# A change to a kernel

A Trainium2 kernel in Tile for eight cores. Each change is traced through the code before it is run; then its result is given, and at the end why.

## The inputs

From the reference program:

~~~python
D_MODEL = 2048
BATCH = 1
SEQ = 256
DEPTH = 2
N_META = 16
D_INNER = 2 * D_MODEL
SSM_HEAD_DIM = 64
SSM_HEADS = D_INNER // SSM_HEAD_DIM
SSM_GROUPS = 8
SSM_STATE = 128
CONV_WIDTH = 4
CHUNK = 128
CONV_DIM = D_INNER + 2 * SSM_GROUPS * SSM_STATE
ATTN_HEADS = 16
ATTN_KV_HEADS = 4
ATTN_HEAD_DIM = 128
ATTN_WIDTH = ATTN_HEADS * ATTN_HEAD_DIM
KV_WIDTH = ATTN_KV_HEADS * ATTN_HEAD_DIM
IDX_HEADS = 16
IDX_DIM = 64
TOPK_MAX = 256
Q_BLOCK = 128
ROPE_THETA = 500000.0
ROPE_FRACTION = 4
EPS = 1e-6
IN_WIDTHS = (
    D_INNER,
    CONV_DIM,
    SSM_HEADS,
    ATTN_WIDTH,
    KV_WIDTH,
    KV_WIDTH,
    ATTN_WIDTH,
    IDX_HEADS * IDX_DIM,
    IDX_DIM,
    IDX_HEADS,
    D_MODEL,
    D_MODEL,
)
N_IN = 20624
kernel_name = "hybrid_ssd_dsa_gated_trunk"
_drawn_inputs = setup_float32
def setup_float32(seed: int = 0) -> dict:
    key = jax.random.key(0)
    ks = jax.random.split(key, 16)
    f32 = jnp.float32
    def normal(k, shape, scale):
        return jax.random.normal(k, shape, f32) * scale
    dt0 = jnp.exp(jax.random.uniform(ks[6], (DEPTH, SSM_HEADS), f32, np.log(1e-3), np.log(1e-1)))
    return {
        "x": normal(ks[0], (BATCH, SEQ, D_MODEL), 1.0),
        "meta_tokens": normal(ks[1], (N_META, D_MODEL), 1.0),
        "norm_w": 1.0 + normal(ks[2], (DEPTH, D_MODEL), 0.02),
        "w_in": normal(ks[3], (DEPTH, D_MODEL, N_IN), D_MODEL ** -0.5),
        "conv_w": normal(ks[4], (DEPTH, CONV_WIDTH, CONV_DIM), CONV_WIDTH ** -0.5),
        "conv_b": normal(ks[5], (DEPTH, CONV_DIM), 0.02),
        "dt_bias": dt0 + jnp.log(-jnp.expm1(-dt0)),
        "a_log": jnp.log(jax.random.uniform(ks[7], (DEPTH, SSM_HEADS), f32, 1.0, 16.0)),
        "d_skip": 1.0 + normal(ks[8], (DEPTH, SSM_HEADS), 0.02),
        "ssm_norm_w": 1.0 + normal(ks[9], (DEPTH, D_INNER), 0.02),
        "w_ssm_out": normal(ks[10], (DEPTH, D_INNER, D_MODEL), D_INNER ** -0.5),
        "q_norm_w": 1.0 + normal(ks[11], (DEPTH, ATTN_HEAD_DIM), 0.02),
        "k_norm_w": 1.0 + normal(ks[12], (DEPTH, ATTN_HEAD_DIM), 0.02),
        "idx_k_norm_w": 1.0 + normal(ks[13], (DEPTH, IDX_DIM), 0.02),
        "w_attn_out": normal(ks[14], (DEPTH, ATTN_WIDTH, D_MODEL), ATTN_WIDTH ** -0.5),
        "w_out": normal(ks[15], (DEPTH, D_MODEL, D_MODEL), D_MODEL ** -0.5),
    }
def setup_float32(seed=0):
    import zlib
    import numpy as np
    out = dict(_drawn_inputs(seed))
    spreads = {}
    factors = {'conv_b': 2.826,
     'd_skip': 5.564,
     'ssm_norm_w': 3.879,
     'q_norm_w': 8.0,
     'k_norm_w': 8.0,
     'idx_k_norm_w': 6.458}
    for name, (base, spread) in spreads.items():
        noise = np.random.default_rng([zlib.crc32(name.encode()), seed]).standard_normal(out[name].shape)
        drawn = base * np.exp(spread * noise) if base else spread * noise
        out[name] = __import__('jax').numpy.asarray(drawn.astype(out[name].dtype))
    for name, factor in factors.items():
        out[name] = (out[name] * factor).astype(out[name].dtype)
    return out
def setup_inputs():
    return {k: jnp.asarray(v).astype(jnp.bfloat16) for k, v in setup_float32(0).items()}
~~~

## The kernel

This version passes the check below. Parts that the changes do not touch are left out, as marked.

~~~python
import numpy as np
import ml_dtypes
from concourse import mybir
import concourse.bass as bass
F32, F16, BF = mybir.dt.float32, mybir.dt.float16, mybir.dt.bfloat16
AF = mybir.ActivationFunctionType
OP = mybir.AluOpType
AX = mybir.AxisListType
GROUP = [list(range(8))]
T, D, NM = 272, 2048, 16
EPS = 1e-6
NEG = -1.0e30
C_Z, C_X, C_B, C_C, C_DT = 0, 4096, 8192, 9216, 10240
C_Q, C_K, C_V, C_ZA = 10304, 12352, 12864, 13376
C_IQ, C_IK, C_IW, C_GS, C_GA = 15424, 16448, 16512, 16528, 18576
STILES = ((0, 128), (128, 72), (200, 72))
LOFF = (0, 272, 416)
TAGS = {"za": "za_ao", "ao": "za_ao", "x0": "x_so", "so0": "x_so", "x1": "x_so1", "so1": "x_so1", "bc": "bc_wo", "wo": "bc_wo"}
QBLK = ((0, 72, 72), (64, 104, 200), (168, 104, 272))
LW = 488
HALVES = (((0, 128), (128, 144)), ((16, 128), (144, 128)))
I32 = mybir.dt.int32
def input_shard_spec():
    return {}
# ... lines 25 to 41 left out
def _tables():
# ... lines 43 to 77 left out
    def pack(d, dt):
        offs, o = {}, 0
        for k, v in d.items():
            offs[k] = (o, o + v.shape[1])
            o += v.shape[1]
        return np.concatenate([np.asarray(v, np.float32) for v in d.values()], axis=1).astype(dt), offs
    f32["mk"] = np.tile(np.array([[1.0, 0.0]], np.float32), (128, 1))
# ... lines 85 to 91 left out
def kernel(tc, ins, outs):
    nc = tc.nc
    PE, V, A, G, S = nc.tensor, nc.vector, nc.scalar, nc.gpsimd, nc.sync
# ... lines 95 to 107 left out
    with ExitStack() as es:
# ... lines 109 to 112 left out
        tw = es.enter_context(tc.sbuf_pool(name="tw", bufs=5))
# ... lines 114 to 119 left out
        idb = cst.tile([128, 128], BF, name="idb")
        xtt = ap.tile([128, 3, D], BF, name="xtt", tag="gA")
        xt = [xtt[:, i, :] for i in range(3)]
        x2 = ins["x"][0]
        actw = cst.tile([1, 1], F32, name="actw")
# ... lines 125 to 127 left out
        A.dma_start(out=xt[2][0:72, :], in_=x2[184:256, :])
        S.dma_start(out=xt[0][16:128, :], in_=x2[0:112, :])
        A.dma_start(out=idb[:], in_=did[:, :])
        S.dma_start(out=xt[1][0:72, :], in_=x2[112:184, :])
        warm = pm.tile([128, 128], F32, name="warm", tag="p")
        zb = cst.tile([128, 128], BF, name="zb")
        V.memset(zb[:], 0.0)
        def keep_warm(warm, n):
            for _ in range(n):
                PE.matmul(warm[:], lhsT=zb[:], rhs=zb[:], start=True, stop=True)
        keep_warm(warm, 72)
        P_CX, P_BX, P_CB, P_CC, P_NS, P_SN, P_Q, P_K, P_I, P_DS, NP_ = 0, 16, 20, 25, 30, 32, 36, 37, 38, 39, 43
        def load_params(l, queues):
            rows = cst.tile([64, 128], BF, name=f"rows{l}")
            V.memset(rows[:], 0.0)
            dd = cst.tile([8, 2], BF, name=f"dd{l}")
            n = 0
            def pd(dst, src):
                nonlocal n
                q, r = queues[n % len(queues)]
                n += 1
                q.dma_start(out=dst, in_=src(r))
            row = lambda o, m, w=128: rows[o:o + m, 0:w]
            pd(row(P_I, 1, 64), lambda r: ins["idx_k_norm_w"][l:l + 1, :])
            pd(dd[:, 0:1], lambda r: ins["dt_bias"][l][bass.ds(r * 8, 8)].rearrange("(p o) -> p o", o=1))
            pd(dd[:, 1:2], lambda r: ins["a_log"][l][bass.ds(r * 8, 8)].rearrange("(p o) -> p o", o=1))
            pd(row(P_Q, 1), lambda r: ins["q_norm_w"][l:l + 1, :])
            pd(row(P_K, 1), lambda r: ins["k_norm_w"][l:l + 1, :])
            pd(row(P_CB, 4), lambda r: ins["conv_w"][l][:, bass.ds(r * 128 + 4096, 128)])
            pd(row(P_CC, 4), lambda r: ins["conv_w"][l][:, bass.ds(r * 128 + 5120, 128)])
            pd(row(P_CB + 4, 1), lambda r: ins["conv_b"][l:l + 1, bass.ds(r * 128 + 4096, 128)])
            pd(row(P_CC + 4, 1), lambda r: ins["conv_b"][l:l + 1, bass.ds(r * 128 + 5120, 128)])
            for j in range(4):
                pd(row(P_CX + 4 * j, 4), lambda r: ins["conv_w"][l][j, bass.ds(r * 512, 512)].rearrange("(k p) -> k p", p=128))
            pd(row(P_BX, 4), lambda r: ins["conv_b"][l][bass.ds(r * 512, 512)].rearrange("(k p) -> k p", p=128))
            pd(row(P_SN, 4), lambda r: ins["ssm_norm_w"][l][bass.ds(r * 512, 512)].rearrange("(k p) -> k p", p=128))
            pd(rows[P_DS:P_DS + 4, :].rearrange("j (h e) -> j h e", h=2), lambda r: ins["d_skip"][l][bass.ds(r * 8, 8)].rearrange("(j h) -> j h", h=2).unsqueeze(2).to_broadcast([4, 2, 64]))
            if l:
                pd(row(P_NS, 2), lambda r: ins["norm_w"][l][bass.ds(r * 256, 256)].rearrange("(k p) -> k p", p=128))
            pr = cst.tile([128, NP_], F32, name=f"prm{l}")
            dx = cst.tile([8, 2], F32, name=f"dx{l}")
            return rows, dd, pr, dx
        def finish_params(rows, dd, pr, dx):
            pp = pq.tile([128, 64], BF, name="prps", tag="y", bufs=1)
            PE.transpose(pp[:], rows[:], idb[0:64, 0:64])
            V.tensor_copy(out=pr[:], in_=pp[:, 0:NP_])
            V.tensor_scalar(pr[:, P_CX:P_NS], pp[:, P_CX:P_NS], 0.5, None, OP.mult)
            V.tensor_scalar(pr[:, P_K:P_K + 1], pr[:, P_K:P_K + 1], k32("mk")[:, 0:1], k32("mk")[:, 1:2], OP.mult, OP.add)
            V.tensor_copy(out=dx[:, 0:1], in_=dd[:, 0:1])
            A.activation(dx[:, 1:2], dd[:, 1:2], AF.Exp)
            V.tensor_scalar(dx[:, 1:2], dx[:, 1:2], -1.0, None, OP.mult)
        nrow = cst.tile([16, 128], BF, name="nrow")
        A.dma_start(out=nrow[:], in_=ins["norm_w"][0].rearrange("(k p) -> k p", p=128))
        nw0 = cst.tile([128, 16], F32, name="nw0")
        W = [{}, {}]
        flight, started = [], []
        seen = cst.tile([1, 128], BF, name="seen")
        nseen = [0]
        def throttle():
            if started and len(flight) > 2:
                S.dma_start(out=seen[:, nseen[0]:nseen[0] + 1], in_=flight.pop(0))
                nseen[0] += 1
        def wtile(name, ncol, kt=16):
            return wp.tile([128, kt, ncol], BF, name=f"w_{name}", tag=TAGS.get(name, name))
        def load_in(l, names, part=None):
            wi = ins["w_in"][l].rearrange("(k p) n -> p k n", p=128)
            spec = {
                "a": (74, [(0, 64, C_IK), (64, 8, pid * 8 + C_DT), (72, 2, pid * 2 + C_IW)]),
                "iq": (128, [(0, 128, pid * 128 + C_IQ)]),
                "q": (256, [(0, 256, pid * 256 + C_Q)]),
                "kv": (128, [(0, 128, kvc + C_K)]),
                "x0": (256, [(0, 256, pid * 512 + C_X)]),
                "x1": (256, [(0, 256, pid * 512 + 256 + C_X)]),
                "bc": (256, [(0, 128, pid * 128 + C_B), (128, 128, pid * 128 + C_C)]),
                "z0": (256, [(0, 256, pid * 512 + C_Z)]),
                "z1": (256, [(0, 256, pid * 512 + 256 + C_Z)]),
                "za": (256, [(0, 256, pid * 256 + C_ZA)]),
                "gs": (256, [(0, 256, pid * 256 + C_GS)]),
                "ga": (256, [(0, 256, pid * 256 + C_GA)]),
            }
            for name in names:
                ncol, parts = spec[name]
                t = W[l][name] if part else wtile(name, ncol)
                nk = 8 if part is not None or started and ncol == 256 else 16
                for k0 in range(0, 16, nk) if part is None else (8 * part,):
                    throttle()
                    for o, n, src in parts:
                        S.dma_start(out=t[:, k0:k0 + nk, o:o + n], in_=wi[:, k0:k0 + nk, src:src + n] if isinstance(src, int) else wi[:, k0:k0 + nk, bass.ds(src, n)])
                    if ncol == 256:
                        flight.append(t[0:1, k0, 0:1])
                W[l][name] = t
        def load_out(l, names):
            for name in names:
                key, r0 = {"ao": ("w_attn_out", 0), "so0": ("w_ssm_out", 0), "so1": ("w_ssm_out", 16), "wo": ("w_out", 0)}[name]
                t = wtile(name, 256)
                for k0 in (0, 8):
                    throttle()
                    S.dma_start(out=t[:, k0:k0 + 8, :], in_=ins[key][l].rearrange("(k p) n -> p k n", p=128)[:, r0 + k0:r0 + k0 + 8, bass.ds(pid * 256, 256)])
                    flight.append(t[0:1, k0, 0:1])
                W[l][name] = t
        hold_t = cst.tile([1, 1], F32, name="hold_t")
        def hold(wt, ap_):
            G.tensor_tensor(hold_t[:], wt[0:1, 0, 0:1], ap_, OP.add)
        load_in(0, ["a"])
        p0 = load_params(0, [(G, gpid), (S, pid), (G, gpid), (A, apid), (G, gpid), (S, pid)])
        load_in(0, ["iq"])
        c16 = cst.tile([128, t16.shape[2]], F16, name="c16")
        S.dma_start(out=c16[:], in_=d16[bass.ds(par, 1), :, :].rearrange("o p f -> (o p) f"))
        c32 = cst.tile([128, t32.shape[2]], F32, name="c32")
        S.dma_start(out=c32[:], in_=d32[bass.ds(par, 1), :, :].rearrange("o p f -> (o p) f"))
        load_in(0, ["q", "kv"])
        visb = cst.tile([64, T // 2], F32, name="visb")
        S.dma_start(out=visb[:], in_=dvis[bass.ds(pid, 1), :, :].rearrange("o a s -> (o a) s"))
        load_in(0, ["bc", "x0"])
        flight.clear()
        started.append(1)
        cb = cst.tile([128, tb.shape[1]], BF, name="cb")
        S.dma_start(out=cb[:], in_=dbf[:, :])
        early = [wtile(n_, 256) for n_ in ("ga",)]
        for t_ in early:
            G.memset(t_[0:1, 0, 0:1], 0.0)
        def k32(n):
            return c32[:, o32[n][0]:o32[n][1]]
        def k16(n):
            return c16[:, o16[n][0]:o16[n][1]]
        def kb(n):
            return cb[:, ob[n][0]:ob[n][1]]
        sel = kb("sel").rearrange("p (h m) -> p h m", h=8)
        nhalf = cst.tile([128, 4], F32, name="nhalf")
        V.memset(nhalf[:], -0.5)
        one1 = cst.tile([128, 1], F32, name="one1")
        V.memset(one1[:], 1.0)
        oneb = cst.tile([128, 1], BF, name="oneb")
        V.memset(oneb[:], 1.0)
        one64 = cst.tile([128, 1], BF, name="one64")
        V.memset(one64[:], 0.0)
        V.memset(one64[0:64, :], 1.0)
        def rsqrt_steps(ss, n, m, scale, eps):
            x = ts_.tile([128, 16], F32, name="nx")
            y = ts_.tile([128, 16], F32, name="ny")
            t = ts_.tile([128, 16], F32, name="nt")
# ... lines 269 to 283 left out
        def prsqrt(ss, n, m, scale, eps, dt=F16):
            y = ts_.tile([128, 4], F32, name="py", bufs=4)
            o = ts_.tile([128, 4], dt, name="po", bufs=2)
            V.tensor_scalar(y[0:n, 0:m], ss, scale, eps, OP.mult, OP.add)
            G.tensor_tensor(o[0:n, 0:m], y[0:n, 0:m], nhalf[0:n, 0:m], OP.pow)
            return o
        def rowbcast(out, cols, tiles):
            for i, (s0, n) in tiles:
                for c_, col in enumerate(cols):
                    PE.matmul(out[:, s0:s0 + n], lhsT=col[0:n, i:i + 1].to_broadcast([n, 128]), rhs=id16[0:n, 0:n], start=(c_ == 0), stop=(c_ == len(cols) - 1))
        TT = tuple(enumerate(STILES))
        def allgather(dst, src, pattern):
            with tc.collective(replica_groups=GROUP, shared_outs=[dst], sems=1) as cc:
                (recv,) = cc.sems
                inc = cc.remote_dma_broadcast_einops(dst, src, remote_sem=recv, repeat=pattern)
                cc.wait_inc(recv, inc, acquire=[dst])
        xds = [ap.tile([128, 768], F16, name=f"xd{i}") for i in range(2)]
        stk = ap.tile([40, T], F32, name="stk")
        spl = ap.tile([96, T], BF, name="spl")
        for t_ in (stk, spl, *xds):
            V.memset(t_[:], 0.0)
        tokdt = ap.tile([128, 3, 40], F32, name="tokdt")
        V.memset(tokdt[:], NEG)
        cbt = ap.tile([128, LW], F16, name="cbt")
        V.memset(cbt[:], 0.0)
        ssx = ap.tile([128, 2, 3], F32, name="ssx")
        V.memset(ssx[:], 1.0)
        junk = ap.tile([128, D], F16, name="junk", tag="gD1")
        junk2 = ap.tile([128, D], F16, name="junk2", tag="gC")
        id16 = cst.tile([128, 128], F16, name="id16")
# ... lines 314 to 319 left out
        nps = pt.tile([128, 16], BF, name="nps", tag="t")
# ... lines 321 to 324 left out
        dg = ap.tile([128, 3, 128], F16, name="dg", tag="vtok")
        for i, (s0, n) in enumerate(STILES):
            V.tensor_scalar(dg[0:n, i, 0:n], id16[0:n, 0:n], rcol[0:n, i:i + 1], None, OP.mult)
        V.tensor_copy(out=nw0[:], in_=nps[:])
        hn = ap.tile([128, 16, T], F16, name="hn", tag="gB")
        ps_a0 = pm.tile([128, T], F32, name="p_a", tag="p")
        def mm_a(k):
            PE.matmul(ps_a0[0:74, :], lhsT=W[0]["a"][:, k, 0:74], rhs=hn[:, k, :], start=(k == 0), stop=(k == 15))
        for k in range(16):
            ps = (pt, pq)[k % 2].tile([128, T], F32, name="xps", tag="tq"[k % 2])
# ... lines 335 to 345 left out
        hs = ap.tile([128, 2, T], F32, name="hs")
        for l in range(2):
# ... lines 348 to 351 left out
            X = {}
            def pc(o, n=1, p=128):
                return prl[0:p, o:o + n]
            def mm(ps, wt, c0, m, nk=16, rhs=None, t0=0, t1=T):
                src = hn if rhs is None else rhs
                for k in range(nk):
                    PE.matmul(ps[0:m, t0:t1], lhsT=wt[:, k, c0:c0 + m], rhs=src[:, k, t0:t1], start=(k == 0), stop=(k == nk - 1))
            def proj(wt, c0, m, name, nk=16, rhs=None, t0=0, t1=T):
                ps = pm.tile([128, T], F32, name=name, tag="p")
                mm(ps, wt, c0, m, nk, rhs, t0, t1)
                return ps
            def rope_rest(x, rp, cos, sin, base=None):
                a = tw.tile([128, T], F16, name="ra", tag="h", bufs=4)
                V.tensor_mul(a[:], x[:] if base is None else base, cos)
                b = tw.tile([128, T], F16, name="rb", tag="h", bufs=4)
                V.tensor_mul(b[:], rp[:], sin)
                V.tensor_add(x[:], a[:], b[:])
            ik = ap.tile([128, T], F16, name="ik")
            ikw = ap.tile([74, T], F16, name="ikw")
            iwdt = ap.tile([10, T], F32, name="iwdt")
            iq = ap.tile([128, T], F16, name="iq")
            iwt = ap.tile([104, 2, 10], F32, name="iwt")
            part = ap.tile([104, 2, T], F32, name="part", tag="part")
            allp = ap.tile([104, 2, T], F32, name="allp")
            qk = ap.tile([128, 3, T], F16, name="qk")
            qr = ap.tile([96, T], F16, name="qr")
            rqs = ap.tile([104, 6], F32, name="rqs")
            rib = ap.tile([64, T // 2], F32, name="rib")
            vt = ap.tile([128, T], F16, name="vt")
            kvs = ap.tile([128, T], F16, name="kvs")
            kvg = ap.tile([128, 4, 2, T], F16, name="kvg", tag="gE")
            vtok = ap.tile([128, 3, 128], F16, name="vtok")
            sc = ap.tile([64, T // 2], F32, name="sc")
            cand = ap.tile([64, 64], F32, name="cand")
            cmin = ap.tile([32, 64], F32, name="cmin")
            thr = ap.tile([64, 1], F32, name="thr")
            wk = [ap.tile([64, T // 2], F32, name="wk0"), ap.tile([64, T // 2], F32, name="wk1")]
            selm = ap.tile([64, T // 2], BF, name="selm")
            maskg = ap.tile([104, 2, T], BF, name="maskg")
            xc = ap.tile([128, 6, T], F16, name="xc", tag="gD0")
            sz = ap.tile([128, 4, T], F16, name="sz", tag="ma")
            gg = ap.tile([128, 4, T], F16, name="gg", tag="gD1")
            g2 = ap.tile([128, 4, T], BF, name="g2")
            sza = ap.tile([128, 2, T], F16, name="sza")
            ya = ap.tile([128, 2, T], F16, name="ya")
            tg = ap.tile([128, 4, T], F16, name="tg")
            rnh = ap.tile([128, 9], F16, name="rnh")
            ssn = pq.tile([128, 16], F32, name="ssn", tag="n", bufs=1)
            V.memset(ssn[:], 1.0)
            SQ = {}
            def square(ps, n, col):
                SQ[col] = sq = tw.tile([128, T], BF, name="sq", tag="sq", bufs=3)
                A.activation(sq[0:n, :], ps[0:n, :], AF.Square, scale=1.0 if n == 128 else 2.0 ** 0.5)
            def square_sum(col):
                n, one = (74, one64) if col == 3 else (128, oneb)
                for i, (s0, nn) in enumerate([t_[:2] for t_ in QBLK] if col < 2 else STILES):
                    PE.matmul(ssn[0:nn, 3 * col + i:3 * col + i + 1], lhsT=SQ[col][0:n, s0:s0 + nn], rhs=one[0:n, :], start=True, stop=True, skip_group_check=True)
            def ev_a():
                ps_a = X["a"]
                V.tensor_scalar(ikw[:], ps_a[0:74, :], pc(P_I, p=74), None, OP.mult)
                A.copy(out=iwdt[:], in_=ps_a[64:74, :])
                square(ps_a, 74, 3)
            def ev_iq():
                A.copy(out=iq[:], in_=X["iq"][:])
            def ev_q(j):
                ps = X["q", j]
                col = pc(P_Q if j < 2 else P_K)
                V.tensor_scalar(qk[:, j, :], ps[:], col, None, OP.mult)
                A.activation(qr[32 * j:32 * j + 32, :], ps[0:32, :], AF.Copy, scale=col[0:32, :])
                square(ps, 128, j)
            def c_ik():
                bs = pq.tile([128, T], F32, name="bs", tag="y", bufs=1)
                PE.matmul(bs[:], lhsT=k16("dup")[0:74, :], rhs=ikw[:], start=True, stop=True)
                rp = (pt if last else pq).tile([128, T], F32, name="rp", tag="t" if last else "q")
                PE.matmul(rp[:], lhsT=k16("rot")[0:74, :], rhs=ikw[:], start=True, stop=True)
                rope_rest(ik, rp, k16("cosi"), k16("sini"), base=bs[:])
                square_sum(3)
            def c_iq():
                rp = (pt if last else pq).tile([128, T], F32, name="rp", tag="t" if last else "q")
                PE.matmul(rp[:], lhsT=k16("permi"), rhs=iq[:], start=True, stop=True)
                rope_rest(iq, rp, k16("cosi"), k16("sini"))
                tps = (pm if last else pt).tile([128, 2, 10], F32, name="iwps", tag="p" if last else "t")
                for t in range(2):
                    PE.transpose(tps[0:104, t, :], iwdt[:, 64 + 104 * t:168 + 104 * t], k32("ident")[0:10, 0:10])
                A.copy(out=iwt[:], in_=tps[0:104, :, :])
            def c_lg():
                for t in range(2):
                    lg = []
                    for h in range(2):
                        lp = (pt if t and h else pq).tile([128, T], F32, name="lg", tag="q" if t == 0 else "yt"[h], **({"bufs": 1} if t and not h else {}))
                        PE.matmul(lp[0:104, :], lhsT=iq[64 * h:64 * h + 64, 64 + 104 * t:168 + 104 * t], rhs=ik[64 * h:64 * h + 64, :], start=True, stop=True)
                        lg.append(lp)
                    r2 = tw.tile([104, T], F32, name="r2", tag="w")
                    A.activation(r2[:], lg[1][0:104, :], AF.Relu)
                    V.tensor_scalar(part[:, t, :], lg[0][0:104, :], 0.0, iwt[:, t, 8:9], OP.max, OP.mult)
                    V.scalar_tensor_tensor(part[:, t, :], r2[:], iwt[:, t, 9:10], part[:, t, :], OP.mult, OP.add)
                with tc.collective(replica_groups=GROUP, shared_outs=[allp[:]], sems=1) as cc:
                    (recv,) = cc.sems
                    inc = cc.remote_dma_broadcast_einops(allp[:], part[:], remote_sem=recv, rearrange="R (S a) t s -> S (R a) t s")
                    cc.wait_inc(recv, inc, acquire=[allp[:]])
                X["mx"] = mx_ = es.enter_context(ExitStack())
                X["mcc"] = mx_.enter_context(tc.collective(replica_groups=GROUP, shared_outs=[kvg[:], maskg[:]], sems=2))
                hold(W[0]["so1"] if last else early[0], allp[0:1, 0, 0:1])
                if last:
                    started.clear()
                load_in(l, ["x1", "z0", "z1", "za"] if last else ["ga", "x1", "z0", "z1", "za"])
            def c_dta():
                X["ab"] = ab = td.tile([8, T], F32, name="ab", tag="d")
                A.activation(ab[:], iwdt[0:8, :], AF.Abs, bias=dxl[:, 0:1])
                A.activation(ab[:], ab[:], AF.Exp, scale=-1.0)
                A.activation(ab[:], ab[:], AF.Ln, bias=1.0)
            def c_dtb():
                rl = td.tile([8, T], F32, name="rl", tag="d")
                V.tensor_scalar(rl[:], iwdt[0:8, :], dxl[:, 0:1], 0.0, OP.add, OP.max)
                V.tensor_add(stk[0:8, :], rl[:], X["ab"][:])
                dta = td.tile([8, T], F32, name="dta", tag="d")
                V.tensor_scalar(dta[:], stk[0:8, :], dxl[:, 1:2], None, OP.mult)
                X["acs"] = acs = td.tile([8, T], F32, name="acs", tag="d")
                V.tensor_tensor_scan(acs[:], one1[0:8, :].to_broadcast([8, T]), dta[:], 0.0, OP.mult, OP.add)
                A.activation(stk[32:40, :], acs[:], AF.Copy, scale=-1.0)
            def c_dtc():
                acs = X["acs"]
                V.tensor_copy(out=spl[0:8, :], in_=acs[:])
                V.tensor_sub(acs[:], acs[:], spl[0:8, :])
                mid = tp.tile([8, T], BF, name="mid")
                V.tensor_copy(out=mid[:], in_=acs[:])
                A.copy(out=spl[32:40, :], in_=mid[:])
                V.tensor_sub(acs[:], acs[:], mid[:])
                A.copy(out=spl[64:72, :], in_=acs[:])
            def c_dtd():
                tps = pt.tile([128, 3, 40], F32, name="dtps", tag="t")
                for i, (s0, n) in enumerate(STILES):
                    PE.transpose(tps[0:n, i, :], stk[:, s0:s0 + n], k32("ident")[0:40, 0:40])
                A.copy(out=tokdt[:, 0, :], in_=tps[:, 0, :])
                A.copy(out=tokdt[0:72, 1:3, :], in_=tps[0:72, 1:3, :])
            def qrope_steps():
                rp = pq.tile([128, T], F32, name="rp", tag="q")
                PE.matmul(rp[0:96, :], lhsT=k16("perm3")[0:96, 0:96], rhs=qr[:], start=True, stop=True)
                a = tw.tile([128, T], F16, name="ra", tag="h", bufs=4)
                V.tensor_mul(a[0:96, :], qr[:], k16("cos3")[0:96, :])
                yield
                b = tw.tile([128, T], F16, name="rb", tag="h", bufs=4)
                V.tensor_mul(b[0:96, :], rp[0:96, :], k16("sin3")[0:96, :])
                yield
                for j in (2, 0, 1):
                    V.tensor_add(qk[0:32, j, :], a[32 * j:32 * j + 32, :], b[32 * j:32 * j + 32, :])
                    yield
            def norm_steps():
                for j in range(3):
                    square_sum(j)
                y = yield from rsqrt_steps(ssn[:, 0:12], 128, 12, 1.0 / 128, EPS)
                V.tensor_copy(out=rnh[:, 3:6], in_=y[:, 9:12])
                yield
                V.tensor_scalar(rnh[:, 0:3], y[:, 6:9], k32("mk")[:, 0:1], k32("mk")[:, 1:2], OP.mult, OP.add)
                V.tensor_sub(rnh[:, 6:9], y[:, 9:12], rnh[:, 3:6])
                V.tensor_scalar(rqs[:], y[0:104, 0:6], 128.0 ** -0.5, None, OP.mult)
            def c_rs():
                drain(norm_steps(), qrope_steps())
            def c_rb():
                rip = pq.tile([128, T], F32, name="rip", tag="q")
                rowbcast(rip, [rnh[:, 3:6], rnh[:, 6:9]], TT)
                for p0_ in (0, 32):
                    A.copy(out=rib[p0_:p0_ + 32, :], in_=rip[p0_:p0_ + 32, p0_ // 32 * 136:p0_ // 32 * 136 + 136])
                rkp = pq.tile([128, T], F32, name="rkp", tag="q")
                rowbcast(rkp, [rnh[:, 0:3]], TT)
                rkb = tw.tile([128, T], F16, name="rkb", tag="h", bufs=4)
                A.copy(out=rkb[:], in_=rkp[:])
                V.tensor_mul(kvs[:], qk[:, 2, :], rkb[:])
                cc = X["mcc"]
                cc.wait_inc(cc.sems[0], cc.remote_dma_broadcast_einops(kvg[:].rearrange("p r j t -> p (r j) t"), kvs[:], remote_sem=cc.sems[0], repeat="R p t -> S p R t"), acquire=[kvg[:]])
            def c_kv():
                A.copy(out=qk[:, 2, :], in_=kvg[:, bass.ds(ka, 1), 0, :].rearrange("p r t -> p (r t)"))
                A.copy(out=vt[:], in_=kvg[:, bass.ds(ka, 1), 1, :].rearrange("p r t -> p (r t)"))
            def c_v():
                vps = pt.tile([128, 3, 128], F16, name="vps", tag="t")
                for i, (s0, n) in enumerate(STILES):
                    PE.transpose(vps[0:n, i, :], vt[:, s0:s0 + n], id16)
                A.copy(out=vtok[:, 0, :], in_=vps[:, 0, :])
                A.copy(out=vtok[0:72, 1:3, :], in_=vps[0:72, 1:3, :])
            def c_scp():
                scp = pt.tile([128, T], F32, name="scp", tag="t")
                for hf in range(2):
                    for t in range(2):
                        PE.matmul(scp[32 * hf:32 * hf + 32, 0:136], lhsT=k32("selr")[0:104, 32 * t:32 * t + 32], rhs=allp[:, t, 136 * hf:136 * hf + 136], start=(t == 0), stop=(t == 1), skip_group_check=True)
                V.tensor_mul(sc[:], scp[0:64, 0:136], rib[:])
                V.tensor_add(sc[:], sc[:], visb[:])
                X["cur"] = sc
            def c_top(r0, r1):
                X["top"] = top_steps(r0, r1)
            def top_steps(r0, r1):
                for r in range(r0, r1):
                    m8 = cand[:, 8 * r:8 * r + 8]
                    V.max(m8, X["cur"][:])
                    yield
                    if r < 7:
                        nxt = wk[r % 2]
                        V.match_replace(nxt[:], m8, X["cur"][:], -3.0e38)
                        X["cur"] = nxt
                        yield
            def topend_steps():
                yield from top_steps(6, 8)
                V.tensor_copy(out=cmin[:], in_=cand[32:64, ::-1])
# ... lines 554 to 563 left out
            def c_mask():
# ... lines 565 to 573 left out
                X["yag"] = yag = ap.tile([128, 8, 2, T], F16, name="yag", tag="gC")
                X["ysg"] = [ap.tile([128, 8, 4, tn], F16, name=f"ysg{hf}", tag="gA" if hf == 0 else "gE") for hf, (t0, tn) in enumerate(HALVES[l])]
# ... lines 576 to 586 left out
            def ev_conv(j):
                ps = X["x", j]
                if j < 4:
                    taps, bias = [P_CX + 4 * i + j for i in range(4)], P_BX + j
                else:
                    o = P_CB if j == 4 else P_CC
                    taps, bias = [o, o + 1, o + 2, o + 3], o + 4
                u = tw.tile([128, T], F16, name="cu", tag="cu", bufs=2)
                A.copy(out=u[:], in_=ps[:])
                X["cv", j] = c = tw.tile([128, T], F16, name="cv", tag="cv", bufs=2)
                A.activation(c[:], ps[:], AF.Identity, bias=pc(bias), scale=pc(taps[3]))
                X["conv"] = conv_steps(c, u, taps)
            def conv_steps(c, u, taps):
                for sh in (1, 2, 3):
                    V.scalar_tensor_tensor(c[:, sh:], u[:, 0:T - sh], pc(taps[3 - sh]), c[:, sh:], OP.mult, OP.add)
                    yield
            def drain(*gens):
                gens = [g for g in gens if g is not None]
                while gens:
                    for g in list(gens):
                        if next(g, 0) == 0:
                            gens.remove(g)
            def ev_silu(j):
                c = X["cv", j]
                th = tw.tile([128, T], F32, name="th", tag="w")
                A.activation(th[:], c[:], AF.Tanh)
                X["th", j] = th
            def ev_silu2(j):
                V.scalar_tensor_tensor(xc[:, j, :], X["th", j][:], 1.0, X["cv", j][:], OP.add, OP.mult)
            def c_cb():
                cbp = pt.tile([128, LW], F32, name="cbp", tag="t")
                for i, (s0, n) in enumerate(STILES):
                    PE.matmul(cbp[0:n, LOFF[i]:LOFF[i] + T - s0], lhsT=xc[:, 4, s0:s0 + n], rhs=xc[:, 5, s0:T], start=True, stop=True)
                A.copy(out=cbt[:, 0:T], in_=cbp[:, 0:T])
                A.copy(out=cbt[0:72, T:LW], in_=cbp[0:72, T:LW])
            def c_xd(j):
                tps = pt.tile([128, 3, 128], F16, name="xtp", tag="t")
                for i, (s0, n) in enumerate(STILES):
                    PE.transpose(tps[0:n, i, :], xc[:, j, s0:s0 + n], id16)
                xd = xds[j % 2]
                for n, i0, ni in ((128, 0, 1), (72, 1, 2)):
                    V.tensor_mul(xd[0:n, 256 * i0:256 * i0 + 256 * ni].rearrange("p (i g e) -> p i g e", i=ni, g=4)[:, :, 0:4:3, :],
                                 tps[0:n, i0:i0 + ni, :].rearrange("p i (h e) -> p i h e", h=2),
                                 tokdt[0:n, i0:i0 + ni, 2 * j:2 * j + 2].unsqueeze(3).to_broadcast([n, ni, 2, 64]))
            def ev_z(j):
                ps = X["z", j]
                th = tw.tile([128, T], F32, name="th", tag="w")
                A.activation(th[:, lo:], ps[:, lo:], AF.Tanh, scale=0.5)
                V.scalar_tensor_tensor(sz[:, j, lo:], th[:, lo:], 1.0, ps[:, lo:], OP.add, OP.mult)
            def c_lp(h):
                lp = pq.tile([128, LW], F32, name="lp", tag="q")
                X["L", h] = L = tp.tile([128, LW], F16, name="L", bufs=4)
                for i, (s0, n) in enumerate(STILES):
                    o, wd = LOFF[i], T - s0
                    PE.matmul(lp[:, o:o + wd], lhsT=sel[0:96, h, :], rhs=spl[:, s0:T], start=True, stop=False, skip_group_check=True)
                    PE.matmul(lp[:, o:o + n], lhsT=idb, rhs=kb("tri")[:, 0:n], start=False, stop=True, skip_group_check=True)
                for i, (s0, n) in enumerate(STILES):
                    o, wd = LOFF[i], T - s0
                    A.activation(L[:, o:o + wd], lp[:, o:o + wd], AF.Exp, bias=tokdt[:, i, 32 + h:33 + h])
            def c_mul(h):
                L = X["L", h]
                V.tensor_mul(L[:], L[:], cbt[:])
            def c_ys(h):
                j, hh = h // 2, h % 2
                if hh == 0:
                    X["ys"] = pq.tile([128, T], F32, name="ys", tag="y", bufs=1)
                ys, L = X["ys"], X["L", h]
                for i, (s0, n) in enumerate(STILES):
                    o, wd = LOFF[i], T - s0
                    PE.matmul(ys[:, s0:T], lhsT=xds[j % 2][0:n, 256 * i + 128 * hh:256 * i + 128 * hh + 128], rhs=L[0:n, o:o + wd], start=(hh == 0 and i == 0), stop=(hh == 1 and i == 2), skip_group_check=True)
                if hh:
                    V.scalar_tensor_tensor(gg[:, j, :], xc[:, j, :], pc(P_DS + j), ys[:], OP.mult, OP.add)
            def c_gg(j):
                V.tensor_mul(gg[:, j, lo:], gg[:, j, lo:], sz[:, j, lo:])
                A.activation(g2[:, j, :], gg[:, j, :], AF.Square)
            def c_ssp():
                ssp = pq.tile([128, 16], F32, name="ssp", tag="y", bufs=1)
                V.memset(ssp[:], 1.0)
                for i, (s0, n) in enumerate(STILES):
                    for j in range(4):
                        PE.matmul(ssp[0:n, i:i + 1], lhsT=g2[:, j, s0:s0 + n], rhs=oneb[:], start=(j == 0), stop=(j == 3), skip_group_check=True)
                X["rg"] = prsqrt(ssp[:, 0:3], 128, 3, 1.0 / 512, 4 * EPS)
            def c_yo():
                rgp = pq.tile([128, T], F32, name="rgp", tag="y", bufs=1)
# ... lines 671 to 673 left out
                for hf, (t0, tn) in enumerate(HALVES[l]):
                    yo = ap.tile([128, 4, tn], F16, name=f"yo{hf}")
# ... lines 676 to 687 left out
            def load_xo():
                X["xo"] = xo = ap.tile([128, 3, 256], BF, name="xo", tag="part")
                S.dma_start(out=xo[0:16, 0, :], in_=ins["meta_tokens"][:, bass.ds(pid * 256, 256)])
                S.dma_start(out=xo[16:128, 0, :], in_=x2[0:112, bass.ds(pid * 256, 256)])
                S.dma_start(out=xo[0:72, 1, :], in_=x2[112:184, bass.ds(pid * 256, 256)])
                S.dma_start(out=xo[0:72, 2, :], in_=x2[184:256, bass.ds(pid * 256, 256)])
            def ev_za(j):
                ps = X["za", j]
                th = tw.tile([128, T], F32, name="th", tag="w")
                A.activation(th[:, lo:], ps[:, lo:], AF.Tanh, scale=0.5)
                V.scalar_tensor_tensor(sza[:, j, lo:], th[:, lo:], 1.0, ps[:, lo:], OP.add, OP.mult)
            UN = [(h, b) for h in range(2) for b in range(3)]
            def c_s(u):
                h, b = UN[u]
                q0, nq, ns = QBLK[b]
                sp = pq.tile([128, T], F32, name="sp", tag="q")
# ... lines 704 to 706 left out
                mx = tp.tile([128, 4], F32, name="mx", bufs=4)
# ... lines 708 to 710 left out
                X["P", u] = P = tp.tile([104, T], F16, name="P", bufs=3)
                A.activation(P[0:nq, 0:ns], sp[0:nq, 0:ns], AF.Exp, bias=mx[0:nq, 1:2], scale=rq, accum_out=mx[0:nq, 2:3])
                X["mx", u] = mx
            def c_q(u):
                h, b = UN[u]
                q0, nq, ns = QBLK[b]
                mx = X["mx", u]
                V.reciprocal(mx[0:nq, 3:4], mx[0:nq, 2:3])
                X["dq", u] = dq = tp.tile([104, 104], F16, name="dq", bufs=3)
                V.tensor_scalar(dq[0:nq, 0:nq], id16[0:nq, 0:nq], mx[0:nq, 3:4], None, OP.mult)
            def key_tiles(ns):
                return [(s0, min(n, ns - s0)) for s0, n in STILES if s0 < ns]
            def c_p(u):
                h, b = UN[u]
                q0, nq, ns = QBLK[b]
                pp = pt.tile([128, 3, 104], F32, name="pp", tag="t")
                X["PT", u] = PT = tp.tile([128, 3, 104], F16, name="PT", bufs=3)
                tiles = key_tiles(ns)
                P = X["P", u]
# ... lines 730 to 735 left out
            def c_o(u):
                h, b = UN[u]
                q0, nq, ns = QBLK[b]
                if b == 0:
                    X["oT"] = pq.tile([128, T], F32, name="oT", tag="n", bufs=1)
# ... lines 741 to 750 left out
            def ev_g(j):
                A.activation(tg[:, j, lo:], X["g", j][:, lo:], AF.Tanh, scale=0.5)
# ... lines 753 to 755 left out
            X["a"] = pm.tile([128, T], F32, name="p_a", tag="p") if last else ps_a0
            X["iq"] = pm.tile([128, T], F32, name="p_iq", tag="p")
            X["q", 0] = pq.tile([128, T], F32, name="p_q", tag="q")
            four = [(X["a"], w["a"], 0, 74, ev_a), (X["iq"], w["iq"], 0, 128, lambda: (ev_iq(), c_dta())), (X["q", 0], w["q"], 0, 128, lambda: ev_q(0))]
            ts0 = HALVES[0][1][0] if last else 0
            if last:
                X["q", 1] = pq.tile([128, T], F32, name="p_q", tag="q")
# ... lines 763 to 767 left out
            for n_, (ps, wt, c0, m, ev) in enumerate(four):
                if last or n_:
                    mm(ps, wt, c0, m, t0=ts0)
                ev()
            def P(key, wt, j, ev, t0=0):
                return lambda: X.__setitem__(key, proj(w[wt], 128 * j, 128, "p_" + wt, t0=t0)), ev
            f = lambda fn, *a: (lambda: fn(*a))
# ... lines 775 to 779 left out
            si = lambda j: f(ev_silu2, j)
            def steps(*fns, top=None):
                def seq():
                    for fn in fns:
                        fn()
                        yield
                return lambda: drain(X.pop("conv", None), top and top(), seq())
            tk = lambda a, b: f(top_steps, a, b)
            slots = [
                [[] if last else [c_ik], None if last else P(("q", 1), "q", 1, f(ev_q, 1)), [] if last else [c_dtb]],
                [[c_iq], P(("q", 2), "kv", 0, f(ev_q, 2)), [c_dtb if last else c_dtc]],
                [[c_lg], cv(4), [c_dtc] if last else []],
                [[c_rs, c_dtd, steps(), st(4)], cv(5), [si(4)]],
                [[steps(), st(5)], cv(0), [c_rb, c_scp, si(5)]],
                [[steps(top=tk(0, 3)), st(0)], gt(2), [si(0)]],
                [[f(c_lp, 0), steps(top=tk(3, 6))], cv(1), []],
                [[f(c_lp, 1), steps(top=topend_steps), c_mask, st(1)], zz(0), [c_cb, si(1)]],
                [[f(c_lp, 2), c_kv, f(c_mul, 0), f(c_mul, 1)], cv(2), [f(c_xd, 0)]],
                [[f(c_lp, 3), steps(f(c_mul, 2)), st(2)], zz(1), [f(c_ys, 0), f(c_ys, 1), f(c_xd, 1), c_v, si(2)]],
                [[f(c_lp, 4), f(c_mul, 3), f(c_gg, 0)], cv(3), [f(c_ys, 2)]],
                [[f(c_lp, 5), steps(f(c_mul, 4)), st(3)], za(0), [f(c_ys, 3), f(c_xd, 2), si(3)]],
                [[f(c_lp, 6), f(c_mul, 5), f(c_gg, 1)], za(1), [f(c_ys, 4)]],
                [[f(c_lp, 7), f(c_mul, 6)], zz(2), [f(c_ys, 5), f(c_xd, 3)]],
                [[f(c_mul, 7)], zz(3), [f(c_ys, 6), f(c_ys, 7)]],
                [[f(c_gg, 2), f(c_gg, 3)], gt(3), [c_ssp]],
                [[], gt(0), []],
                [[c_yo], gt(1), []],
            ]
            a0 = 8
            for u in range(6):
                slots[a0 + u + 1][0].insert(0, f(c_q, u))
                slots[a0 + u + 2][2].insert(0, f(c_o, u))
            for u in range(6):
                slots[a0 + u + 1][2].insert(0, f(c_p, u))
            for u in range(6):
                slots[a0 + u][2].insert(0, f(c_s, u))
            slots[15][2].insert(0, slots[15][2].pop())
            for chain, pr, mid in slots:
                p, ev = pr or (lambda: None, lambda: None)
                for c in chain:
                    c()
                p()
                for c in mid:
                    c()
                ev()
            yar = X["yag"][:].rearrange("p r j t -> p (r j) t")
            pieces = HALVES[l]
            ma = ap.tile([128, 2, T], F32, name="ma", tag="ma")
# ... lines 828 to 834 left out
            else:
                hst = ap.tile([128, 2, 256], F32, name="hst", tag="part")
                for i in range(2):
                    tps = pt.tile([128, 256], F32, name="hps", tag="t")
# ... lines 839 to 841 left out
            mgg = [ap.tile([128, 8, 2, tn], F16, name=f"mgg{hf}", tag=f"gD{hf}") for hf, (t0, tn) in enumerate(pieces)]
            if last:
                fin = [ap.tile([128, 8, 256], BF, name=f"og{i}", tag="gC" if i else "gC1") for i in range(2)]
            else:
                fin = [ap.tile([128, 8, 2, tn], F16, name=f"hwg{hf}", tag="gC" if hf else "gC1") for hf, (t0, tn) in enumerate(pieces)]
                fin += [ap.tile([128, 8, 2], F32, name=f"ssg{hf}") for hf in range(2)]
# ... lines 848 to 850 left out
            def bcast(dst, src, sem, pattern):
                inc = cc.remote_dma_broadcast_einops(dst, src, remote_sem=sem, repeat=pattern)
                cc.wait_inc(sem, inc, acquire=[dst])
            for hf, (t0, tn) in enumerate(pieces):
                mg = ap.tile([128, 2, tn], F16, name=f"mg{hf}", tag=f"yo{hf}")
                for j in range(2):
                    ps = pm.tile([128, T], F32, name="p_so", tag="p")
                    for k in range(32):
                        PE.matmul(ps[:, 0:tn], lhsT=w[f"so{k // 16}"][:, k % 16, 128 * j:128 * j + 128], rhs=X["ysg"][hf][:, k // 4, k % 4, :], start=(k == 0), stop=(k == 31))
                    t2 = tw.tile([128, T], F32, name="t2", tag="w")
# ... lines 861 to 869 left out
            KJ = [*range(0, 16, 2), *range(1, 16, 2)]
            if not last:
                for k in range(2):
                    ps = pt.tile([128, T], BF, name="hps", tag="t")
# ... lines 874 to 876 left out
                hn = ap.tile([128, 16, T], F16, name="hn", tag="gB")
                def wo_mm(hf, j):
                    t0, tn = pieces[hf]
                    PW[hf, j] = ps = pm.tile([128, T], F32, name="p_wo", tag="p")
                    for n_, k in enumerate(KJ):
                        PE.matmul(ps[:, 0:tn], lhsT=w["wo"][:, k, 128 * j:128 * j + 128], rhs=mgg[hf][:, k // 2, k % 2, :], start=(n_ == 0), stop=(n_ == 15))
                def wo_ev(hf, j):
                    t0, tn = pieces[hf]
                    ps = PW[hf, j]
                    V.scalar_tensor_tensor(hs[:, j, t0:t0 + tn], ps[:, 0:tn], 0.5, hs[:, j, t0:t0 + tn], OP.mult, OP.add)
                    V.tensor_scalar(HW[hf][:, j, :], hs[:, j, t0:t0 + tn], p1[2][:, P_NS + j:P_NS + j + 1], None, OP.mult)
                    A.activation(HQ[hf][:, j, 0:tn], hs[:, j, t0:t0 + tn], AF.Square)
                def h_sum(hf):
                    for i, (s0, n) in TL[hf]:
                        for j in range(2):
                            PE.matmul(hsp[0:n, 2 * hf + i:2 * hf + i + 1], lhsT=HQ[hf][:, j, s0:s0 + n], rhs=oneb[:], start=(j == 0), stop=(j == 1), skip_group_check=True)
                    ssr = ap.tile([128, 2], F32, name=f"ssr{hf}")
                    V.tensor_copy(out=ssr[:], in_=hsp[:, 2 * hf:2 * hf + 2])
                    bcast(fin[2 + hf][:], ssr[:], sems[4 + hf], "R p t -> S p R t")
                def h_rs(hf):
                    sst = ts_.tile([128, 2], F32, name="sst")
                    V.reduce_sum(sst[:], fin[2 + hf][:].rearrange("p r c -> p c r"), axis=AX.X)
                    RC[hf] = prsqrt(sst[:], 128, 2, 1.0 / D, EPS)
                def h_bc(hf, then=None):
                    t0, tn = pieces[hf]
                    rp2 = pq.tile([128, T], F32, name="rp2", tag="y", bufs=1)
                    rowbcast(rp2, [RC[hf]], TL[hf])
                    rbc = ap.tile([128, tn], F16, name=f"rbc{hf}")
                    V.tensor_copy(out=rbc[:], in_=rp2[:, 0:tn])
                    for r in range(8):
                        V.tensor_mul(hn[:, 2 * r:2 * r + 2, t0:t0 + tn], fin[hf][:, r, :, :], rbc[:].unsqueeze(1).to_broadcast([128, 2, tn]))
                        if then and r == 2:
                            then()
                TL = (((0, (0, 128)),), ((0, (0, 72)), (1, (72, 72))))
                HW = [ap.tile([128, 2, tn], F16, name=f"hw{hf}") for hf, (t0, tn) in enumerate(pieces)]
                HQ = [tw.tile([128, 2, 144], BF, name="hq", tag="hq", bufs=2) for hf in range(2)]
                RC, PW = {}, {}
                hsp = pq.tile([128, 16], F32, name="hsp", tag="n", bufs=1)
# ... lines 915 to 928 left out
                keep_warm(pm.tile([128, 128], F32, name="warm", tag="p"), 10)
# ... lines 930 to 939 left out
            else:
                for i in range(2):
                    ot = ap.tile([128, 256], BF, name=f"ot{i}")
                    ps = pm.tile([128, 256], F32, name="p_out", tag="p")
# ... lines 944 to 954 left out
~~~

## The check

Each version is built for the chip and then run in the instruction-level simulator with its race detector on. The run must end, and the outputs must be finite and agree with the reference within bounds. A version can fail by a data race, a semaphore race, a deadlock, NaN or inf, wrong values, a read of memory that it has not written, or a refusal by the build. The simulator fills memory that was never written with NaN and refuses most reads of bytes that still belong to an earlier tile. Tile gives a tile its slot at its first write; tiles of one tag take their slots in the order in which the code first writes them, while other ready work may be reordered; a deadlock over slots is found when the kernel is built.

## Change 1, to the kernel above

~~~diff
--- before.py
+++ after.py
@@ -207,7 +207,7 @@
             }
             for name in names:
                 ncol, parts = spec[name]
-                t = W[l][name] if part else wtile(name, ncol)
+                t = W[l][name] if part is not None and name in W[l] else wtile(name, ncol)
                 nk = 8 if part is not None or started and ncol == 256 else 16
                 for k0 in range(0, 16, nk) if part is None else (8 * part,):
                     throttle()
@@ -227,7 +227,7 @@
                 W[l][name] = t
         hold_t = cst.tile([1, 1], F32, name="hold_t")
         def hold(wt, ap_):
-            G.tensor_tensor(hold_t[:], wt[0:1, 0, 0:1], ap_, OP.add)
+            G.tensor_tensor(hold_t[:], wt[0:1, 8, 0:1], ap_, OP.add)
         load_in(0, ["a"])
         p0 = load_params(0, [(G, gpid), (S, pid), (G, gpid), (A, apid), (G, gpid), (S, pid)])
         load_in(0, ["iq"])
@@ -243,9 +243,9 @@
         started.append(1)
         cb = cst.tile([128, tb.shape[1]], BF, name="cb")
         S.dma_start(out=cb[:], in_=dbf[:, :])
-        early = [wtile(n_, 256) for n_ in ("ga",)]
-        for t_ in early:
-            G.memset(t_[0:1, 0, 0:1], 0.0)
+        W[0]["ga"] = wtile("ga", 256)
+        G.memset(W[0]["ga"][0:1, 8, 0:1], 0.0)
+        load_in(0, ["ga"], 0)
         def k32(n):
             return c32[:, o32[n][0]:o32[n][1]]
         def k16(n):
@@ -451,10 +451,14 @@
                     cc.wait_inc(recv, inc, acquire=[allp[:]])
                 X["mx"] = mx_ = es.enter_context(ExitStack())
                 X["mcc"] = mx_.enter_context(tc.collective(replica_groups=GROUP, shared_outs=[kvg[:], maskg[:]], sems=2))
-                hold(W[0]["so1"] if last else early[0], allp[0:1, 0, 0:1])
+                c_dtc()
+                hold(W[0]["so1" if last else "ga"], allp[0:1, 0, 0:1])
                 if last:
                     started.clear()
-                load_in(l, ["x1", "z0", "z1", "za"] if last else ["ga", "x1", "z0", "z1", "za"])
+                    load_in(l, ["x1"])
+                else:
+                    load_in(l, ["ga"], 1)
+                    load_in(l, ["x1", "z0", "z1", "za"])
             def c_dta():
                 X["ab"] = ab = td.tile([8, T], F32, name="ab", tag="d")
                 A.activation(ab[:], iwdt[0:8, :], AF.Abs, bias=dxl[:, 0:1])
@@ -471,13 +475,13 @@
                 A.activation(stk[32:40, :], acs[:], AF.Copy, scale=-1.0)
             def c_dtc():
                 acs = X["acs"]
-                V.tensor_copy(out=spl[0:8, :], in_=acs[:])
-                V.tensor_sub(acs[:], acs[:], spl[0:8, :])
+                G.tensor_copy(out=spl[0:8, :], in_=acs[:])
+                G.tensor_tensor(acs[:], acs[:], spl[0:8, :], OP.subtract)
                 mid = tp.tile([8, T], BF, name="mid")
-                V.tensor_copy(out=mid[:], in_=acs[:])
-                A.copy(out=spl[32:40, :], in_=mid[:])
-                V.tensor_sub(acs[:], acs[:], mid[:])
-                A.copy(out=spl[64:72, :], in_=acs[:])
+                G.tensor_copy(out=mid[:], in_=acs[:])
+                G.tensor_copy(out=spl[32:40, :], in_=mid[:])
+                G.tensor_tensor(acs[:], acs[:], mid[:], OP.subtract)
+                G.tensor_copy(out=spl[64:72, :], in_=acs[:])
             def c_dtd():
                 tps = pt.tile([128, 3, 40], F32, name="dtps", tag="t")
                 for i, (s0, n) in enumerate(STILES):
@@ -519,6 +523,9 @@
                 V.tensor_mul(kvs[:], qk[:, 2, :], rkb[:])
                 cc = X["mcc"]
                 cc.wait_inc(cc.sems[0], cc.remote_dma_broadcast_einops(kvg[:].rearrange("p r j t -> p (r j) t"), kvs[:], remote_sem=cc.sems[0], repeat="R p t -> S p R t"), acquire=[kvg[:]])
+                if last:
+                    hold(W[0]["z0"], kvs[0:1, 0:1])
+                    load_in(l, ["z0", "z1", "za"])
             def c_kv():
                 A.copy(out=qk[:, 2, :], in_=kvg[:, bass.ds(ka, 1), 0, :].rearrange("p r t -> p (r t)"))
                 A.copy(out=vt[:], in_=kvg[:, bass.ds(ka, 1), 1, :].rearrange("p r t -> p (r t)"))
@@ -591,9 +598,9 @@
                 else:
                     o = P_CB if j == 4 else P_CC
                     taps, bias = [o, o + 1, o + 2, o + 3], o + 4
-                u = tw.tile([128, T], F16, name="cu", tag="cu", bufs=2)
+                u = tw.tile([128, T], F16, name="cu", tag="cu", bufs=3)
                 A.copy(out=u[:], in_=ps[:])
-                X["cv", j] = c = tw.tile([128, T], F16, name="cv", tag="cv", bufs=2)
+                X["cv", j] = c = tw.tile([128, T], F16, name="cv", tag="cv", bufs=3)
                 A.activation(c[:], ps[:], AF.Identity, bias=pc(bias), scale=pc(taps[3]))
                 X["conv"] = conv_steps(c, u, taps)
             def conv_steps(c, u, taps):
@@ -787,18 +794,18 @@
             tk = lambda a, b: f(top_steps, a, b)
             slots = [
                 [[] if last else [c_ik], None if last else P(("q", 1), "q", 1, f(ev_q, 1)), [] if last else [c_dtb]],
-                [[c_iq], P(("q", 2), "kv", 0, f(ev_q, 2)), [c_dtb if last else c_dtc]],
-                [[c_lg], cv(4), [c_dtc] if last else []],
-                [[c_rs, c_dtd, steps(), st(4)], cv(5), [si(4)]],
-                [[steps(), st(5)], cv(0), [c_rb, c_scp, si(5)]],
-                [[steps(top=tk(0, 3)), st(0)], gt(2), [si(0)]],
-                [[f(c_lp, 0), steps(top=tk(3, 6))], cv(1), []],
-                [[f(c_lp, 1), steps(top=topend_steps), c_mask, st(1)], zz(0), [c_cb, si(1)]],
-                [[f(c_lp, 2), c_kv, f(c_mul, 0), f(c_mul, 1)], cv(2), [f(c_xd, 0)]],
-                [[f(c_lp, 3), steps(f(c_mul, 2)), st(2)], zz(1), [f(c_ys, 0), f(c_ys, 1), f(c_xd, 1), c_v, si(2)]],
+                [[c_iq], P(("q", 2), "kv", 0, f(ev_q, 2)), [c_dtb] if last else []],
+                [[c_lg], cv(4), []],
+                [[c_rs, c_dtd, steps()], cv(5), []],
+                [[st(4), steps()], cv(0), [c_rb, c_scp, si(4)]],
+                [[st(5), steps(top=tk(0, 3))], cv(1), [si(5)]],
+                [[f(c_lp, 0), st(0), steps(top=tk(3, 6))], gt(2), [si(0)]],
+                [[f(c_lp, 1), st(1), c_kv, steps(top=topend_steps), c_mask], cv(2), [c_cb, si(1)]],
+                [[f(c_lp, 2), f(c_mul, 0), f(c_mul, 1)], zz(0), [f(c_xd, 0)]],
+                [[f(c_lp, 3), steps(f(c_mul, 2)), st(2)], zz(1), [f(c_ys, 0), f(c_ys, 1), f(c_xd, 1), si(2)]],
                 [[f(c_lp, 4), f(c_mul, 3), f(c_gg, 0)], cv(3), [f(c_ys, 2)]],
-                [[f(c_lp, 5), steps(f(c_mul, 4)), st(3)], za(0), [f(c_ys, 3), f(c_xd, 2), si(3)]],
-                [[f(c_lp, 6), f(c_mul, 5), f(c_gg, 1)], za(1), [f(c_ys, 4)]],
+                [[f(c_lp, 5), steps(f(c_mul, 4))], za(0), [f(c_ys, 3), f(c_xd, 2)]],
+                [[st(3), f(c_lp, 6), f(c_mul, 5), f(c_gg, 1)], za(1), [f(c_ys, 4), si(3)]],
                 [[f(c_lp, 7), f(c_mul, 6)], zz(2), [f(c_ys, 5), f(c_xd, 3)]],
                 [[f(c_mul, 7)], zz(3), [f(c_ys, 6), f(c_ys, 7)]],
                 [[f(c_gg, 2), f(c_gg, 3)], gt(3), [c_ssp]],
@@ -814,6 +821,7 @@
             for u in range(6):
                 slots[a0 + u][2].insert(0, f(c_s, u))
             slots[15][2].insert(0, slots[15][2].pop())
+            slots[9][2].append(c_v)
             for chain, pr, mid in slots:
                 p, ev = pr or (lambda: None, lambda: None)
                 for c in chain:
~~~

### Trace

1. Hunks in diff order.
 - `load_in`: tile reuse now tests `part is not None and name in W[l]`.
 - `hold`: reads k index 8 of a weight tile instead of 0.
 - `early` is replaced by `W[0]["ga"]`, a one-element memset at k 8, and `load_in(0, ["ga"], 0)`.
 - `c_lg`: calls `c_dtc()` before the hold; layer 0 loads only half 1 of `ga`; the last layer loads only `x1`.
 - `c_dtc`: seven V and A operations become G operations on `spl`, `acs`, `mid`.
 - `c_rb`: the last layer holds `W[0]["z0"]` on `kvs`, then loads `z0`, `z1`, `za`.
 - `cu`, `cv`: bufs 2 to 3.
 - `slots` is reordered: `c_dtc` leaves, `c_kv` moves to slot 7, `c_v` is appended to slot 9.

2. `load_in` with part 0 on `ga`. `W[0]["ga"]` exists, so `t` is that tile; `nk` is 8 and the loop is `(0,)`. The DMA writes `t[:, 0:8, 0:256]`. `throttle` sees `flight` freshly cleared, so it issues nothing; then `flight` is [ga k0=0]. With part 1 the loop is `(8,)` and the same tile receives k 8..15. Both halves together cover k 0..15, which `mm` reads. For a name not yet in `W[l]`, part 0 still makes a tile, as before.

3. Is the byte that `hold` reads written? Layer 0: `G.memset(W[0]["ga"][0:1, 8, 0:1], 0.0)` writes exactly `wt[0:1, 8, 0:1]`. Half 0 does not cover k 8, so the early DMA and the hold touch different bytes. The half 1 DMA overwrites k 8 after the hold has read it; Tile records that write-after-read and the write after the memset. For the last layer `so1` of layer 0 was loaded in halves `(0, 8)`, so k 8 is real data, and `x1` shares tag `x_so1`, so its first write follows the release of `so1`, which includes the hold.

4. Throttle in layer 0. Taking only the printed loads, after `ga` half 1 `flight` holds 2 entries. `x1` half 0: length 2, no wait, then 3. `x1` half 1: pops ga k0=0 and reads `ga[0:1,0,0:1]`, written by the half 0 DMA. The number of appended entries is unchanged (two for `ga`), so the column count in `seen` stays as it was.

5. `c_dtc` on G. Operands `spl` (BF), `acs` (F32), `mid` (BF) are all in SBUF, so the rule that GpSimd has no PSUM access is respected. Mixed F32 and BF inputs to `G.tensor_tensor` already occur in `hold`. `spl[32:40]` is written from `mid[0:8]`, and `spl[64:72]` from `acs[0:8]`: starts 0, 32 and 64. Can one Pool operation read lanes that another core wrote without a wait? The Trainium skill warns that consecutive Pool instructions are no barrier between the Q7 cores and asks for a semaphore wait. Here `mid` and `acs` are tiles with a plain read-after-write, and Tile generates semaphores for tracked dependencies. The skill does not say that a differing start partition is refused for a Pool copy. The numbers: `spl` gets hi, mid and low parts, each residual computed from the rounded part, so the sum survives any rounding of the cast.

6. Is `acs` present at the new call? Layer 0: `c_dtb` is in slot 0's middle and `c_lg` in slot 2's chain. Last: `c_dtb` is in slot 1's middle. `X["ab"]` is made by `c_dta` in the `iq` evacuation, before the slots. Outside `c_dtc`, `spl` is first read by `c_lp(0)` in slot 6. The layer-1 rewrite of `spl` follows layer 0's matmul reads through tile tracking. Closed.

7. Could the Pool queue block? `c_dtc` depends on `c_dtb`'s V work and stands before the hold, which waits for `allp`. The broadcast of `part` is issued before both in the code. Nothing `c_dtc` needs comes from behind the hold.

8. Last-layer `c_rb`. `hold` reads `W[0]["z0"]` at k 8, loaded in layer 0, and `kvs`, written two lines before. Layer 1's `z0` (tag `z0`) is first written afterwards. `za` (tag `za_ao`) comes after layer 0's `ao` and ahead of anything `c_mask` loads in slot 7. `P` looks up `w[wt]` late; `zz(0)` runs in slot 8 and `za(0)` in slot 11, after slot 4. S loads wait for `kvs`, whose broadcast precedes them. No cycle follows.

9. Conv chain (`st`, `cv`, `zz` definitions are left out; `st(j)` is taken as `ev_silu` and `cv(j)` as the projection with `ev_conv`). `X["conv"]` holds one generator:
 - conv 4 set in slot 2, drained in 3; `st(4)` in 4.
 - conv 5 set in 3, drained in 4; `st(5)` in 5.
 - conv 0 set in 4, drained in 5; `st(0)` in 6.
 - conv 1 set in 5, drained in 6; `st(1)` in 7.
 - conv 2 set in 7, nothing sets it in 8, drained in 9 before `st(2)`.
 - conv 3 set in 10, drained in 11; `st(3)` in 12.
 No generator is overwritten undrained, and each tanh follows its taps.

10. `cv` slots. At slot 4, cv 4, cv 5 and cv 0 use three slots. cv 1 in slot 5 takes cv 4's slot, whose last reader `si(4)` ran in slot 4. cv 2 takes cv 5's after `si(5)`. With three bufs no allocation precedes its release. The extra space is 2 × 544 bytes per partition; the total cannot be formed from the printed lines.

11. Consumers of `xc`. `c_cb` (slot 7) needs xc 4 and 5: `si` in slots 4 and 5. `c_mul(0)` in slot 8 follows `c_cb`. `c_xd(0)` in 8 after `si(0)` in 6; `c_xd(1)` in 9 after `si(1)` in 7; `c_xd(2)` in 11 after `si(2)` in 9; `c_xd(3)` in 13 after `si(3)` in 12. `gt(2)` in slot 6 needs `ga`, already loaded. `tk(0,3)`, `tk(3,6)` and topend run in slots 5, 6, 7 after `c_scp` in 4.

12. `c_kv` in slot 7 reads `kvg` after the acquire in `c_rb`, with the collective perhaps still open (the close is left out). Peers send `kvg` without needing this core's mask, so the A copies end. It writes `qk[:, 2, :]` after `kvs` read it. `ysg1` shares tag `gE` with `kvg` and is written later. `c_v` ends slot 9's middle; `c_o(0)` reads `vtok` in slot 10. `c_s(0)` is in slot 8, after `c_kv`.

13. Forecast: no fault found. The riskiest new accesses are the partition-shifting Pool copies into `spl`, closed by Tile's tracked dependencies on `mid` and `acs`, and the split `ga` tile, closed by the memset at k 8 and the write-after-read on the hold. Remaining doubt lies in the unseen space total and `c_mask`.

Verdict before the run: it passes the check (chance of passing: 82 in 100).

### Result

The version passed the check.

## Why change 1 passed

A near version read memory that it had not written, or went out of bounds:

~~~text
concourse.bass_interp.WorkerFailure: Worker process crashed during simulation: 1 (exit code 1), 2 (exit code 1), 3 (exit code 1), 4 (exit code 1), 5 (exit code 1), 6 (exit code 1), 7 (exit code 1)
Worker 1 raised RuntimeError: Attempt to read data for sbuf tensor w_ga_268 (id: 29) accessed memory that's potentially conflicting with
- w_ga_266 (line 191, id: 28)
(The other workers' errors are in this exception's `raised`, and on stderr.)
~~~

From that version to this one (the hunks that bear on the fault; 5 others are left out):

~~~diff
--- before.py
+++ after.py
@@ -208,5 +208,5 @@
             for name in names:
                 ncol, parts = spec[name]
-                t = W[l][name] if part else wtile(name, ncol)
+                t = W[l][name] if part is not None and name in W[l] else wtile(name, ncol)
                 nk = 8 if part is not None or started and ncol == 256 else 16
                 for k0 in range(0, 16, nk) if part is None else (8 * part,):
~~~

The easiest place to break was which tile the first call `load_in(0, ["ga"], 0)` fills. The code first does `W[0]["ga"] = wtile("ga", 256)` and memsets element `[0:1, 8, 0:1]`. The line `t = W[l][name] if part is not None and name in W[l] else wtile(name, ncol)` then picks that same tile for part 0. The DMA fills k 0 to 7, the hold reads k 8, which the memset wrote, and `load_in(l, ["ga"], 1)` fills k 8 to 15 afterwards.

The near version tested only `if part`. Zero is false, so part 0 called `wtile` again and rebound `W[0]["ga"]` to the new tile. The memset stayed in the older one, and k 8 of the new tile had no write before `hold(W[0]["so1" if last else "ga"], ...)`.

The message fits: a read of `w_ga_268` met bytes that still counted as `w_ga_266`, so both tiles lie on the same bytes. It names no instruction; the hold is the likely reader, since the throttle's `t[0:1, k0, 0:1]` at k0 = 0 was written and the projections come after half 1.

The deciding rule is the checker's, from the message: most reads of bytes of an earlier tile through a new one are refused, this one among them. Part 0 being false comes from the code. The near version on a chip: not run.

The trace in hindsight. The forecast was right. Step 2 decided it: "`W[0]["ga"]` exists, so `t` is that tile", joined in step 3 to the memset at k 8, the element the hold reads. The last step names the memset and the write-after-read as what closes the split tile; the reuse test stands only in steps 1 and 2.

Step 1 is false in "seven V and A operations": the removed lines of `c_dtc` hold six, four on V and two on A. Step 8 is false in "written two lines before": `V.tensor_mul(kvs[:], qk[:, 2, :], rkb[:])` stands four lines above the hold, which changes nothing in the argument.

The pass settles for the checker the open space total, the Pool copies to starts 32 and 64, and the slot order. Step 9 took `st`, `cv` and `zz` on a guess; step 12 left open where the collective closes, and step 8 rested on unseen lines of `c_mask`, which step 13 names as a doubt.

To carry over. When a load is split into numbered parts and one part number is 0, check that the tile-reuse test tells 0 from None, and that an element written early to protect a later read lies in the very tile that the read reaches.
